# A change to a kernel

A Trainium2 kernel in raw Bass. Each change is traced through the code before it is run; then its result is given, and at the end why.

## The inputs

From the reference program:

~~~python
D_MODEL = 1024
BATCH = 1
SEQ = 512
DEPTH = 2
N_MIXERS = 2
MEM_LEN = 256
EPS = 1e-6
HG_HEADS = 8
HG_DIM = D_MODEL // HG_HEADS
HG_WIDTH = HG_HEADS * HG_DIM
HG_CHUNK = 64
GM_CHUNK = 128
GM_GROUPS = 8
GM_WIDTH = 2 * D_MODEL
GM_GROUP_DIM = GM_WIDTH // GM_GROUPS
XA_HEADS = 4
XA_DIM = D_MODEL // XA_HEADS
XA_WIDTH = XA_HEADS * XA_DIM
D_FF = 2816
N_HGRN = (DEPTH + 1) // 2
N_GMLP = DEPTH // 2
HG_IN = 4 * HG_WIDTH + XA_WIDTH
GM_IN = 2 * GM_WIDTH + XA_WIDTH
kernel_name = "hybrid_hgrn2_gmlp_memory_macaron"
_drawn_inputs = setup_inputs
def setup_inputs(seed: int = 0) -> dict:
    key = jax.random.key(seed)
    ks = iter(jax.random.split(key, 32))
    def nrm(shape, scale):
        return jax.random.normal(next(ks), shape, jnp.float32) * scale
    def gain(shape):
        return 1.0 + nrm(shape, 0.05)
    return {
        "x": nrm((BATCH, SEQ, D_MODEL), 1.0),
        "mem": nrm((BATCH, MEM_LEN, D_MODEL), 1.0),
        "mem_norm": gain((D_MODEL,)),
        "lb_logits": nrm((DEPTH + 1, HG_WIDTH), 0.1),
        "ffn1_norm": gain((DEPTH, D_MODEL)),
        "ffn1_w_in": nrm((DEPTH, D_MODEL, 2 * D_FF), D_MODEL ** -0.5),
        "ffn1_w_out": nrm((DEPTH, D_FF, D_MODEL), D_FF ** -0.5),
        "mix_norm": gain((DEPTH, D_MODEL)),
        "mem_w_kv": nrm((DEPTH, D_MODEL, 2 * XA_WIDTH), D_MODEL ** -0.5),
        "hgrn_w_in": nrm((N_HGRN, D_MODEL, HG_IN), D_MODEL ** -0.5),
        "hgrn_gnorm": gain((N_HGRN, HG_DIM)),
        "hgrn_w_out": nrm((N_HGRN, HG_WIDTH + XA_WIDTH, D_MODEL), (HG_WIDTH + XA_WIDTH) ** -0.5),
        "gmlp_w_in": nrm((N_GMLP, D_MODEL, GM_IN), D_MODEL ** -0.5),
        "gmlp_ln_g": gain((N_GMLP, GM_WIDTH)),
        "gmlp_ln_b": nrm((N_GMLP, GM_WIDTH), 0.02),
        "gmlp_w_s": nrm((N_GMLP, GM_GROUPS, GM_CHUNK, GM_CHUNK), GM_CHUNK ** -0.5),
        "gmlp_b_s": 1.0 + nrm((N_GMLP, GM_GROUPS, GM_CHUNK), 0.1),
        "gmlp_w_out": nrm((N_GMLP, GM_WIDTH + XA_WIDTH, D_MODEL), (GM_WIDTH + XA_WIDTH) ** -0.5),
        "ffn2_norm": gain((DEPTH, D_MODEL)),
        "ffn2_w_in": nrm((DEPTH, D_MODEL, 2 * D_FF), D_MODEL ** -0.5),
        "ffn2_w_out": nrm((DEPTH, D_FF, D_MODEL), D_FF ** -0.5),
        "final_norm": gain((D_MODEL,)),
    }
def setup_inputs(seed=0):
    import zlib
    import numpy as np
    out = dict(_drawn_inputs(seed))
    spreads = {}
    factors = {'mem_norm': 8.0,
     'lb_logits': 49.357,
     'gmlp_ln_g': 18.53,
     'gmlp_ln_b': 46.871,
     'hgrn_gnorm': 5.54,
     'gmlp_b_s': 6.622,
     'ffn2_norm': 6.035}
    for name, (base, spread) in spreads.items():
        noise = np.random.default_rng([zlib.crc32(name.encode()), seed]).standard_normal(out[name].shape)
        drawn = base * np.exp(spread * noise) if base else spread * noise
        out[name] = __import__('jax').numpy.asarray(drawn.astype(out[name].dtype))
    for name, factor in factors.items():
        out[name] = (out[name] * factor).astype(out[name].dtype)
    return out
~~~

## The kernel

This version passes the check below. Parts that the changes do not touch are left out, as marked.

~~~python
from contextlib import ExitStack
import numpy as np
import concourse.bass as bass
from concourse import mybir
from concourse.alu_op_type import AluOpType as ALU
F32 = mybir.dt.float32
F32R = mybir.dt.float32r
I32 = mybir.dt.int32
ACT = mybir.ActivationFunctionType
AX_X = mybir.AxisListType.X
P = 128
EPS = 1e-6
D = 1024
DB = D // P
T = 512
MEM = 256
MB = MEM // P
FF = 2816
FB = FF // P
HEADS = 8
CHUNK = 64
NCH = T // CHUNK
TB = T // P
GW = 2048
GB = GW // P
GROUPS = 8
XH = 4
# ... lines 28 to 38 stand in the diff
assert NROWS <= P
class Phase:
    quad = 0
    group = 0
    def __init__(self, units, groups):
        self.q0, self.g0 = Phase.quad, Phase.group
# ... lines 45 to 50 left out
def hybrid_trunk(nc, a, out):
# ... lines 52 to 54 left out
    for kind, units, groups in (("ffn_in", 44, 44), ("ffn_out", 24, 8), ("hgrn_in", 40, 40), ("hgrn_out", 16, 8),
                                ("ffn_in", 44, 44), ("ffn_out", 24, 8), ("ffn_in", 44, 44), ("ffn_out", 24, 8),
                                ("gmlp_in", 40, 40), ("gmlp_out", 24, 8), ("ffn_in", 44, 44), ("ffn_out", 24, 8)):
# ... lines 58 to 66 left out
    OUT_ROWS = {"ffn_out": [(0, 0, 8), (8, 8, 8), (16, 16, FB - 16)],
# ... lines 68 to 73 left out
    with ExitStack() as ctx:
        def sb(name, shape, dt=F32):
            return ctx.enter_context(nc.sbuf_tensor(name, shape, dt))
        sems = {}
        def sem(name):
            if name not in sems:
# ... lines 80 to 88 stand in the diff
        rstd = sb("rstd", [P, T])
        sq = sb("sq", [P, 2, T])
        tmp = sb("tmp", [P, 6, T])
        pair = sb("pair", [P, 2, T])
        bs_all = sb("bs_all", [P, GROUPS, P])
        q_row = sb("q_row", [P, P])
        small = sb("small", [P, 96])
        with nc.sbuf_tensor("h_hi", [P, DB, T], F32R) as h_hi, nc.sbuf_tensor("h_lo", [P, DB, T], F32R) as h_lo:
# ... lines 97 to 99 left out
        with nc.sbuf_tensor("act_hi", [P, 24, T], F32R) as act_hi, nc.sbuf_tensor("act_lo", [P, 24, T], F32R) as act_lo:
            pass
        work = sb("work", [P, 48, T])
        acc = [ctx.enter_context(nc.psum_tensor(f"acc{i}", [P, T], F32)) for i in range(LANES)]
        mix = [ctx.enter_context(nc.psum_tensor(f"mix{i}", [P, T], F32)) for i in range(4)]
        sq_sum, sq_one = sq[:, 0, :], sq[:, 1, :]
        mem_hi = act_hi[:, 0:4, :].rearrange("p b (k m) -> p (b k) m", k=2)
        mem_lo = act_lo[:, 0:4, :].rearrange("p b (k m) -> p (b k) m", k=2)
        mem_raw = work[:, 40:44, :].rearrange("p b t -> p (b t)").rearrange("p (mb c) -> p mb c", mb=MB)
        mem_g = work[:, 44:48, :].rearrange("p b (k m) -> p (b k) m", k=2)
        mem_junk = work[:, 36:38, :].rearrange("p b t -> p (b t)")
        x_raw = work[:, 16:24, :].rearrange("p b t -> p (b t)").rearrange("p (tb c) -> p tb c", tb=TB)
        vec_rows = work[:, 38, 0:P]
        def f32(ap):
            return ap.bitcast(F32)
        def loop(eng, lo, hi, body):
            if hi - lo == 1:
                body(lo)
            else:
                with eng.Fori(lo, hi) as it:
# ... lines 120 to 127 stand in the diff
        acc_read = sem("acc_read")
        xg_ready, h_hi_ready, h_lo_ready = sem("xg_ready"), sem("h_hi_ready"), sem("h_lo_ready")
        sq_ready, sq_sum_ready = sem("sq_ready"), sem("sq_sum_ready")
        ss_done, var_ready, std_ready, rstd_ready = (sem("ss_done"), sem("var_ready"), sem("std_ready"),
# ... lines 132 to 134 left out
        class Attention:
# ... lines 136 to 142 left out
            def load(self, pool):
                pool.wait_ge(unit_done, LANES * self.ph.q0)
# ... lines 145 to 242 left out
        class Hgrn:
# ... lines 244 to 254 left out
            def tensor(self, pe, h, j, finish):
# ... lines 256 to 276 left out
                if j == 1:
                    pe.wait_ge(sem("khat_t_ready"), n + 1)
                    pe.wait_ge(sem("v_t_ready"), n + 1)
                    for c in range(NCH - 1):
                        half, cols = slice(CHUNK * (c % 2), CHUNK * (c % 2 + 1)), pairs[c // 2]
                        bank = mix[3 * (c % 2)]
# ... lines 283 to 310 left out
                        dve.scalar_tensor_tensor(tmp[:, 5, :], mix[1][:], vecs[:, ROWS["hgrn_gnorm"]:ROWS["hgrn_gnorm"] + 1],
                                                 tmp[:, 5, :], ALU.mult, ALU.mult).then_inc(sem("o_scaled"), 1)
# ... lines 313 to 318 left out
                                          ALU.subtract).then_inc(sem("o_lo"), 1)
# ... lines 320 to 359 left out
                                           ALU.add).then_inc(sem("b_ready"), 1)
                    dve.wait_ge(sem("b_ready"), h + 1)
# ... lines 362 to 402 left out
                            act.wait_ge(sem("o_lo"), n)
                        act.activation(tmp[:, 4, :], mix[1][:], ACT.Square).then_inc(sem("o_squared"), 1)
                    if own:
                        act.wait_ge(sem("b_ready"), h + 1)
# ... lines 407 to 410 left out
            def pool(self, pool, h, j, own, mixer, finish):
# ... lines 412 to 426 left out
                if j == 1 and own:
# ... lines 428 to 431 left out
                    pool.tensor_tensor(self.q, tmp[:, 0, :], tmp[:, 1, :], ALU.mult).then_inc(sem("q_ready"), 1)
                if j == 2 and own:
                    pool.wait_ge(sem("f_exp"), h + 1)
                    stand_alone(pool)
                    pool.tensor_scalar(tmp[:, 3, :], tmp[:, 3, :], 1.0, None, ALU.add).then_inc(sem("f_den"), 1)
                    pool.wait_ge(sem("f_ready"), h + 1)
                    stand_alone(pool)
                    pool.tensor_scalar(self.k, tmp[:, 3, :], -1.0, 1.0, ALU.mult, ALU.add).then_inc(sem("k_ready"), 1)
                if j == 3 and own:
# ... lines 441 to 445 left out
                    pool.tensor_tensor(self.qdec, self.q, self.eb, ALU.mult).then_inc(sem("qdec_ready"), 1)
                    pool.wait_ge(sem("enb_ready"), h + 1)
                    pool.tensor_tensor(self.kinv, self.k, self.enb, ALU.mult).then_inc(sem("qdec_ready"), 1)
                    pool.wait_ge(sem("rest_exp"), h + 1)
                    pool.tensor_tensor(self.khat, self.k, tmp[:, 2, :], ALU.mult).then_inc(sem("khat_ready"), 1)
# ... lines 451 to 463 stand in the diff
                pool.affine_select(out=self.w_raw, in_=self.w_raw, compare_op=ALU.is_ge, fill=0.0, base=0,
                                   pattern=[[0, GROUPS], [-1, P]], channel_multiplier=1).then_inc(sem("ws_masked"), 1)
            def setup_tensor(self, pe, s):
# ... lines 467 to 567 left out
                dve.scalar_tensor_tensor(q_row[:], self.row_sums[:, g, :], vecs[:, bass.ds(ROWS["gmlp_ln_b"] + m, 1)],
                                         bs_all[:, g, :], ALU.mult, ALU.add).then_inc(sem("q_row_ready"), 1)
# ... lines 570 to 579 left out
            def mix_pool(self, pool, bt, j):
# ... lines 581 to 584 left out
                pool.tensor_tensor(t, t, work[:, 24 + m, :], ALU.mult).then_inc(sem("mix_prod"), 1)
            def mix_scalar(self, act, bt, j):
                m = LANES * bt + j
                act.wait_ge(sem("mix_prod"), m + 1)
                act.activation(act_hi[:, m, :], tmp[:, 4 + j % 2, :], ACT.Copy).then_inc(sem("mix_hi"), 1)
        v_stats_sb = sb("v_stats_sb", [P, TB, 4, 6])
        in_phases = [i for i, (kind, _) in enumerate(phases) if kind.endswith("_in")]
        mixes = {}
        for i, (kind, ph) in enumerate(phases):
            if kind == "hgrn_in":
                mixes[i] = (Attention(0, ph, 0, 24), Hgrn(ph))
            if kind == "gmlp_in":
                mixes[i] = (Attention(1, ph, 24, 32), Gmlp(ph))
# ... lines 598 to 607 stand in the diff
                return bass.ds(block * P, P)
            for layer in range(2):
                def kv_body(it, fresh=False):
                    for j in range(LANES):
                        load(4 * layer + it, j, kv_w[layer][:, :, cols(LANES * it + j)], fresh=fresh)
# ... lines 613 to 616 left out
            for kind, ph in phases:
# ... lines 618 to 640 left out
                else:
                    w = (ffn_w[n_ffn] if kind == "ffn_out" else hgrn_w if kind == "hgrn_out" else gmlp_w)[1]
                    rows = OUT_ROWS[kind]
# ... lines 644 to 649 left out
            out_v = out[0].rearrange("(tb p) c -> p tb c", p=P)
            for tb in range(TB):
                sp.wait_ge(sem("rows_by_vector" if tb % 2 == 0 else "rows_by_scalar"), tb // 2 + 1)
                sp.dma_start(out_v[:, tb, :], out_rows[:, tb, :]).then_inc(sem("stored"), 16)
            sp.wait_ge(sem("stored"), 16 * TB)
# ... lines 655 to 711 stand in the diff
            kv_turn(7, 3)
            h_parts = [(h_hi[:, k, :], h_lo[:, k, :]) for k in range(DB)]
            def in_unit(ph, s, it, j, first=False):
                def each(i):
                    pe.wait_ge(h_lo_ready, DB * s + i + 1)
                pe.wait_ge(acc_read, ph.g0 + LANES * it + j - 3)
                unit(ph.q0 + it, j, h_parts, acc[j][:], True, True, each if first and j == 0 else None)
                if first and j == 0:
                    if s == 0:
                        pe.wait_ge(sem("v_staged"), 32)
                    pe.wait_ge(sq_sum_ready, DB * (s + 1))
                    pe.matmul(mix[3][:], ones[:], sq_sum, start=True, stop=True).then_inc(ss_done, 1)
            s = n_ffn = 0
            for i, (kind, ph) in enumerate(phases):
# ... lines 726 to 765 left out
                else:
                    rows = OUT_ROWS[kind]
# ... lines 768 to 777 left out
                                        pe.wait_ge(sem("o_lo"), k + 1)
# ... lines 779 to 788 left out
                    def turn_out(it, g):
                        for gg in ([g - 1] if g else []) + ([g] if g == LANES - 1 else []):
                            m_ = LANES * it + gg
# ... lines 792 to 814 left out
            pe.wait_ge(sq_sum_ready, DB * (s + 1))
            pe.wait_ge(acc_read, Phase.group)
            for tb in range(TB):
                m = pe.matmul(acc[0][:, tb:tb + 1], sq_sum[:, tb * P:(tb + 1) * P], ones[:, 0:1], start=True, stop=True)
            m.then_inc(ss_done, 1)
        @block.vector
# ... lines 821 to 872 stand in the diff
            def h_rest(s, m_, t):
                dve.wait_ge(h_hi_ready, DB * s + m_ + 1)
                dve.tensor_tensor(h_lo[:, m_, :], t, f32(h_hi[:, m_, :]), ALU.subtract).then_inc(h_lo_ready, 1)
            def kv_body(it, first=False):
                def take(j):
                    dve.wait_ge(unit_done, LANES * it + j + 1)
# ... lines 879 to 896 stand in the diff
                dve.wait_ge(std_ready, s + 1)
                dve.reciprocal(rstd[:], rstd[:]).then_inc(rstd_ready, 1)
                dve.wait_ge(rstd_ready, s + 1)
            s = n_ffn = 0
            for i, (kind, ph) in enumerate(phases):
                if kind == "ffn_in":
# ... lines 903 to 906 left out
                    def body(it, first=False):
                        f0 = FB * n_ffn + 2 * it
                        def gate(j):
                            dve.wait_ge(unit_done, LANES * (ph.q0 + it) + j + 1)
                            dve.tensor_tensor(tmp[:, j, :], acc[j][:], rstd[:], ALU.mult).then_inc(acc_read, 1)
                        def up(j):
                            gate(j)
                            dve.wait_ge(acc_read, ph.g0 + LANES * it + j + 1)
                            dve.wait_ge(silu_done, f0 + j // 2 + 1)
                            dve.tensor_tensor(tmp[:, j, :], tmp[:, j, :], tmp[:, j - 1, :], ALU.mult).then_inc(prod_done, 1)
                        def rest(j):
                            f = 2 * it + j // 2
# ... lines 919 to 925 stand in the diff
                        gate(0)
                        lo(ph.q0 + it, 3)
                        up(1)
# ... lines 929 to 934 stand in the diff
                    loop(dve, 1, FB // 2, body)
# ... lines 936 to 985 stand in the diff
                    loop(dve, 2, 4, u_body)
                else:
                    rows = OUT_ROWS[kind]
                    nr = len(rows)
# ... lines 990 to 992 left out
                    def body(it, beside=None, last=False):
                        def take(g):
                            m_, t = LANES * it + g, tmp[:, 4 + g % 2, :]
                            dve.wait_ge(unit_done, LANES * (ph.q0 + nr * it + nr - 1) + g + 1)
                            dve.scalar_tensor_tensor(x[:, m_, :], acc[g][:], scale, x[:, m_, :], ALU.mult,
                                                     ALU.add).then_inc(acc_read, 1)
                            dve.wait_ge(acc_read, ph.g0 + m_ + 1)
                            if final and m_ >= 2:
                                dve.wait_ge(sem("out_turned"), m_ - 1)
                            gained(s, m_, t)
                            if not final:
# ... lines 1004 to 1015 stand in the diff
                        def beside(u):
                            if u < LANES:
                                hg.vector(dve, HEADS, u, False, True, True)
                            if u == LANES:
                                hg.vector(dve, HEADS + 1, 0, False, False, True)
# ... lines 1021 to 1040 left out
            dve.tensor_scalar(fin, acc[0][:, 0:TB], 1.0 / D, EPS, ALU.mult, ALU.add).then_inc(var_ready, 1)
            dve.wait_ge(std_ready, s + 1)
            dve.reciprocal(fin, fin).then_inc(rstd_ready, 1)
            dve.wait_ge(rstd_ready, s + 1)
            dve.wait_ge(sem("out_staged"), DB)
            for tb in (0, 2):
                dve.tensor_scalar(out_rows[:, tb, :], out_rows[:, tb, :], fin[:, tb:tb + 1], None,
# ... lines 1048 to 1071 stand in the diff
            def kv_body(it, first=False):
                def take(q, j, first):
# ... lines 1074 to 1095 stand in the diff
            s = n_ffn = 0
            for i, (kind, ph) in enumerate(phases):
                if kind == "ffn_in":
                    def body(it, first=False):
                        f0 = FB * n_ffn + 2 * it
                        def silu(j):
                            act.wait_ge(acc_read, ph.g0 + LANES * it + j + 1)
                            act.activation(tmp[:, j, :], tmp[:, j, :], ACT.Silu).then_inc(silu_done, 1)
# ... lines 1104 to 1110 stand in the diff
                        silu(0)
                        hi(ph.q0 + it, 3)
# ... lines 1113 to 1152 stand in the diff
                            if j == 1:
# ... lines 1154 to 1168 stand in the diff
                    loop(act, 2, 4, u_body)
                else:
                    nr = len(OUT_ROWS[kind])
                    s += 1
                    final = s == len(in_phases)
                    def body(it, beside=None, last=False):
                        def take(g):
                            m_, t = LANES * it + g, tmp[:, 4 + g % 2, :]
                            if not final:
                                h_top(s, m_, t)
                            else:
                                act.wait_ge(sem("out_turned"), m_ + 1)
                                act.activation(out_rows[:, :, m_ * P:(m_ + 1) * P],
                                               mix[g][:].rearrange("p (tb c) -> p tb c", tb=TB),
# ... lines 1183 to 1195 stand in the diff
                    if kind == "hgrn_out":
                        hg = mixes[i - 1][1]
                        def beside(u):
# ... lines 1199 to 1219 left out
            for tb in (1, 3):
                act.activation(out_rows[:, tb, :], out_rows[:, tb, :], ACT.Copy,
                               scale=fin[:, tb:tb + 1]).then_inc(sem("rows_by_scalar"), 1)
        @block.gpsimd
# ... lines 1224 to 1237 stand in the diff
            pool.memset(small[:, 40:41], EPS).then_inc(sem("consts"), 1)
            mask, restart = pair[:, 0, :].bitcast(I32), pair[:, 1, :]
            pool.memset(mask, 1).then_inc(sem("masks"), 1)
# ... lines 1241 to 1251 left out
            def squares(s, m_, source, count):
                pool.wait_ge(source, count)
                if not (type(m_) is int and m_ == 0 and s == 0):
                    pool.wait_ge(sq_sum_ready, DB * s + m_)
                pool.tensor_tensor(sq_one, x[:, m_, :], x[:, m_, :], ALU.mult).then_inc(sq_ready, 1)
                pool.wait_ge(sq_ready, DB * s + m_ + 1)
                pool.tensor_tensor(sq_sum, sq_sum, sq_one, ALU.add).then_inc(sq_sum_ready, 1)
            def store_k(q, j):
                pool.wait_ge(acc_read, LANES * q + j + 1)
                stand_alone(pool)
                pool.dma_start(k_scratch[LANES * q + j], tmp[:, j, 0:MEM]).then_inc(sem(f"k_stored{j}"), 16)
            def store_v(q, j):
# ... lines 1264 to 1274 stand in the diff
                    if j:
                        store_v(it, j - 1)
            kv_body(0, first=True)
            loop(pool, 1, 8, kv_body)
            store_v(7, 3)
            s = 0
            for i, (kind, ph) in enumerate(phases):
                if kind == "hgrn_in":
# ... lines 1283 to 1291 left out
                    loop(pool, 2, HEADS, body)
                    for j in range(LANES):
                        hg.pool(pool, HEADS, j, False, True, True)
                    hg.pool(pool, HEADS + 1, 0, False, False, True)
# ... lines 1296 to 1307 stand in the diff
                    if kind == "gmlp_out":
                        pool.wait_ge(sem("mix_lo"), GB)
                    pool.memset(sq_sum, 0.0).then_inc(sem("sq_zeroed"), 1)
                    pool.wait_ge(sem("sq_zeroed"), s)
                    def body(it):
                        for g in range(LANES):
                            m_ = LANES * it + g
# ... lines 1315 to 1331 left out
    for i, (shape, dtype) in enumerate(_OUTS):
# ... lines 1333 to 1337 left out
~~~

## The check

Each version is built for the chip and then run in the instruction-level simulator with its race detector on. The run must end, and the outputs must be finite and agree with the reference within bounds. A version can fail by a data race, a semaphore race, a deadlock, NaN or inf, wrong values, a read of memory that it has not written, or a refusal by the build. The simulator fills memory that was never written with NaN and refuses most reads of bytes that still belong to an earlier tile.

## Change 1, to the kernel above

~~~diff
--- before.py
+++ after.py
@@ -28,11 +28,11 @@
 XSCALE = 256 ** -0.5
 KU = 8
 LANES = 4
+VECTORS = (("mem_norm", DB), ("ffn1_norm", 2 * DB), ("mix_norm", 2 * DB), ("ffn2_norm", 2 * DB),
+           ("final_norm", DB), ("lb_logits", 3 * DB), ("hgrn_gnorm", 1), ("gmlp_ln_g", GB), ("gmlp_ln_b", GB))
 ROWS = {}
 _at = 0
-for _name, _n in (("mem_norm", DB), ("ffn1_norm", 2 * DB), ("mix_norm", 2 * DB), ("ffn2_norm", 2 * DB),
-                  ("final_norm", DB), ("lb_logits", 3 * DB), ("hgrn_gnorm", 1), ("gmlp_ln_g", GB),
-                  ("gmlp_ln_b", GB)):
+for _name, _n in VECTORS:
     ROWS[_name] = _at
     _at += _n
 NROWS = _at
@@ -80,9 +80,10 @@
                 sems[name] = ctx.enter_context(nc.semaphore(name))
             return sems[name]
         x = sb("x", [P, DB, T])
-        raw = sb("raw", [P, LANES, KU, P])
-        w_hi = sb("w_hi", [P, 2, KU, P], F32R)
-        w_lo = sb("w_lo", [P, 2, KU, P], F32R)
+        with nc.sbuf_tensor("raw", [P, LANES, KU, P], F32) as raw:
+            pass
+        w_lo = sb("w_lo", [P, LANES, KU, P], F32R)
+        w_hi = sb("w_hi", [P, LANES, KU, P], F32R)
         ident = sb("ident", [P, P])
         ones = sb("ones", [P, P])
         vecs = sb("vecs", [P, NROWS])
@@ -120,8 +121,8 @@
                     body(it)
         def stand_alone(eng):
             eng.sem_inc(sem("wait_passed"), 1)
-        def nxt(q, j):
-            return (q, j + 1) if j + 1 < LANES else (q + 1, 0)
+        def ahead(q, j):
+            return (q, j + 2) if j + 2 < LANES else (q + 1, j - 2)
         w_loaded = [sem(f"w_loaded{j}") for j in range(LANES)]
         w_hi_ready, w_lo_ready = sem("w_hi_ready"), sem("w_lo_ready")
         unit_done = sem("unit_done")
@@ -451,13 +452,14 @@
         class Gmlp:
             def __init__(self, phase):
                 self.ph = phase
-                self.w_raw = work[:, 14:16, :].rearrange("p b (k s) -> p (b k) s", s=P)
+                self.w_raw = pair[:].rearrange("p b (k s) -> p (b k) s", s=P)
                 self.w_turned = pair[:].rearrange("p b (k s) -> p (b k) s", s=P)
                 self.row_sums = sq[:].rearrange("p b (k s) -> p (b k) s", s=P)
                 self.mean_var = small[:, 48:56].rearrange("p (n z) -> p n z", z=2)
                 self.v_rstd = small[:, 56:60]
             def setup_pool(self, pool):
-                pool.wait_ge(unit_done, LANES * self.ph.q0)
+                pool.wait_ge(sem("o_lo"), HEADS)
+                pool.wait_ge(sem("b_ready"), HEADS)
                 pool.dma_start(self.w_raw, a["gmlp_w_s"][0].rearrange("g t s -> t g s")).then_inc(sem("ws_loaded"), 16)
                 pool.dma_start(bs_all[:], a["gmlp_b_s"][0:1].to_broadcast([P, GROUPS, P])).then_inc(sem("bs_loaded"), 16)
                 pool.wait_ge(sem("ws_loaded"), 16)
@@ -598,10 +600,11 @@
         block = ctx.enter_context(nc.Block())
         @block.sync
         def _(sp):
-            sp.dma_start(mem_raw, a["mem"][0].rearrange("(mb p) c -> p mb c", p=P)).then_inc(sem("mem_loaded"), 16)
+            for mb in range(MB):
+                sp.dma_start(mem_raw[:, mb, :], a["mem"][0, mb * P:(mb + 1) * P, :]).then_inc(sem(f"mem_loaded{mb}"), 16)
             def load(q, j, src, nkb=KU, fresh=False):
                 if not fresh:
-                    sp.wait_ge(w_lo_ready, LANES * q + j - 3)
+                    sp.wait_ge(unit_done, LANES * q + j - 3)
                     stand_alone(sp)
                 sp.dma_start(raw[:, j, 0:nkb, :], src).then_inc(w_loaded[j], 16)
             def cols(block):
@@ -655,57 +658,64 @@
         @block.tensor
         def _(pe):
             pe.wait_ge(sem("consts"), 4)
-            pe.wait_ge(sem("rows_loaded"), 16 * 9)
-            pe.transpose(mix[3][:, 0:NROWS], vec_rows[0:NROWS, :], ident[0:NROWS, 0:NROWS]).then_inc(sem("vecs_turned"), 1)
-            pe.wait_ge(sem("mem_normed"), MB)
-            for kb in range(DB):
-                if kb == 6:
-                    pe.wait_ge(sem("vecs_ready"), 1)
-                for mb in range(MB):
+            for mb in range(MB):
+                pe.wait_ge(sem(f"mem_loaded{mb}"), 16)
+                for kb in range(DB):
                     m = pe.transpose(mix[kb // 2][:, (kb % 2) * MEM + mb * P:(kb % 2) * MEM + (mb + 1) * P],
                                      mem_raw[:, mb, kb * P:(kb + 1) * P], ident[:])
-                if kb % 2:
-                    m.then_inc(sem("mem_turned"), 1)
-            pe.wait_ge(sem("x_loaded"), 16)
-            for m_ in range(DB):
-                if m_ == LANES:
-                    pe.wait_ge(sem("mem_gained"), DB)
-                bank = acc[m_] if m_ < LANES else mix[m_ - LANES]
+                    if mb == MB - 1 and kb % 2:
+                        m.then_inc(sem("mem_turned"), 1)
+            pe.wait_ge(sem("rows_loaded"), 16 * 9)
+            pe.transpose(acc[2][:, 0:NROWS], vec_rows[0:NROWS, :], ident[0:NROWS, 0:NROWS]).then_inc(sem("vecs_turned"), 1)
+            pe.wait_ge(sem("mem_rstd_wide"), MB)
+            for mb in range(MB):
+                m = pe.matmul(acc[3][:, mb * P:(mb + 1) * P], tmp[:, 5, mb * P:(mb + 1) * P], ident[:], start=True,
+                              stop=True)
+            m.then_inc(sem("mem_rstd_row"), 1)
+            def turn_x(u):
+                if u == 0:
+                    pe.wait_ge(sem("x_loaded"), 16)
+                if u >= 2:
+                    pe.wait_ge(sem("x_ready"), u - 1)
                 for tb in range(TB):
-                    m = pe.transpose(bank[:, tb * P:(tb + 1) * P], x_raw[:, tb, m_ * P:(m_ + 1) * P], ident[:])
+                    m = pe.transpose(mix[2 + u % 2][:, tb * P:(tb + 1) * P], x_raw[:, tb, u * P:(u + 1) * P], ident[:])
                 m.then_inc(sem("x_turned"), 1)
             def unit(q, j, operands, bank, start, stop, each=None):
                 pe.wait_ge(w_lo_ready, LANES * q + j + 1)
-                w = j % 2
                 last = len(operands) - 1
                 for i, (hi, lo) in enumerate(operands):
                     if each:
                         each(i)
-                    pe.matmul(bank, w_hi[:, w, i, :], hi, start=(start and i == 0), stop=False)
-                    pe.matmul(bank, w_hi[:, w, i, :], lo, start=False, stop=False)
-                    m = pe.matmul(bank, w_lo[:, w, i, :], hi, start=False, stop=(stop and i == last))
+                    pe.matmul(bank, w_hi[:, j, i, :], hi, start=(start and i == 0), stop=False)
+                    pe.matmul(bank, w_hi[:, j, i, :], lo, start=False, stop=False)
+                    m = pe.matmul(bank, w_lo[:, j, i, :], hi, start=False, stop=(stop and i == last))
                 m.then_inc(unit_done, 1)
             mem_parts = [(mem_hi[:, k, :], mem_lo[:, k, :]) for k in range(DB)]
             def kv_turn(q, j, first=False):
                 n = LANES * q + j
                 pe.wait_ge(acc_read, n + 1)
-                if not first:
-                    pe.wait_ge(sem("v_staged"), n - 3)
+                if not (first and j < 2):
+                    pe.wait_ge(sem("v_staged"), n - 1)
                 for mb in range(MB):
-                    m = pe.transpose(mix[j][:, mb * P:(mb + 1) * P], tmp[:, j, mb * P:(mb + 1) * P], ident[:])
+                    m = pe.transpose(mix[j % 2][:, mb * P:(mb + 1) * P], tmp[:, j, mb * P:(mb + 1) * P], ident[:])
                 m.then_inc(sem("kv_turned"), 1)
             def kv_body(it, first=False):
                 for j in range(LANES):
                     if first and j == 0:
                         pe.wait_ge(sem("mem_lo_ready"), 1)
-                        pe.wait_ge(sem("x_ready"), DB)
+                    if first and j == 2:
+                        pe.wait_ge(sem("vecs_ready"), 1)
+                    if first and j == 3:
+                        pe.wait_ge(sem("mem_rstd_ready"), 1)
                     if not first:
                         pe.wait_ge(acc_read, LANES * it + j - 3)
                     unit(it, j, mem_parts, acc[j][:, 0:MEM], True, True)
                     if j:
                         kv_turn(it, j - 1, first)
                     elif not first:
-                        kv_turn(it - 1, 3, False) if type(it) is not int or it > 1 else kv_turn(0, 3, True)
+                        kv_turn(it - 1, 3)
+                    if type(it) is int and it < 2:
+                        turn_x(LANES * it + j)
             kv_body(0, first=True)
             kv_body(1)
             loop(pe, 2, 8, kv_body)
@@ -821,52 +831,54 @@
         def _(dve):
             def lo(q, j):
                 dve.wait_ge(w_hi_ready, LANES * q + j + 1)
-                dve.tensor_tensor(w_lo[:, j % 2], raw[:, j], f32(w_hi[:, j % 2]), ALU.subtract).then_inc(w_lo_ready, 1)
-            dve.wait_ge(sem("mem_squared"), MB)
-            mss = small[:, 60:62]
-            dve.tensor_scalar(mss, mss, 1.0 / D, EPS, ALU.mult, ALU.add).then_inc(sem("mem_var"), 1)
-            dve.wait_ge(sem("mem_std"), 1)
-            dve.reciprocal(mss, mss).then_inc(sem("mem_rstd"), 1)
-            dve.wait_ge(sem("mem_rstd"), 1)
-            for mb in range(MB):
-                dve.tensor_scalar(mem_raw[:, mb, :], mem_raw[:, mb, :], mss[:, mb:mb + 1], None,
-                                  ALU.mult).then_inc(sem("mem_normed"), 1)
+                dve.tensor_tensor(w_lo[:, j], raw[:, j], f32(w_hi[:, j]), ALU.subtract).then_inc(w_lo_ready, 1)
             dve.wait_ge(sem("vecs_turned"), 1)
-            dve.tensor_copy(vecs[:], mix[3][:, 0:NROWS]).then_inc(sem("vecs_ready"), 1)
+            dve.tensor_copy(vecs[:], acc[2][:, 0:NROWS]).then_inc(sem("vecs_ready"), 1)
             dve.wait_ge(sem("vecs_ready"), 1)
             for kb in range(DB):
                 dve.wait_ge(sem("mem_turned"), kb // 2 + 1)
                 g = ROWS["mem_norm"] + kb
                 dve.tensor_scalar(mem_g[:, kb, :], mix[kb // 2][:, (kb % 2) * MEM:(kb % 2 + 1) * MEM], vecs[:, g:g + 1],
                                   None, ALU.mult).then_inc(sem("mem_gained"), 1)
-            for m_ in range(LANES):
-                dve.wait_ge(sem("x_turned"), m_ + 1)
-                dve.tensor_copy(x[:, m_, :], acc[m_][:]).then_inc(sem("x_ready"), 1)
+            lo(0, 0)
             dve.wait_ge(sem("mem_hi_ready"), 1)
             dve.tensor_tensor(mem_lo, mem_g, f32(mem_hi), ALU.subtract).then_inc(sem("mem_lo_ready"), 1)
-            lo(0, 0)
-            for m_ in range(LANES, DB):
-                dve.wait_ge(sem("x_turned"), m_ + 1)
-                dve.tensor_copy(x[:, m_, :], mix[m_ - LANES][:]).then_inc(sem("x_ready"), 1)
-            lg = [vecs[:, ROWS["lb_logits"] + DB * i:ROWS["lb_logits"] + DB * (i + 1)] for i in range(3)]
-            top, e = small[:, 64:72], [small[:, 72 + 8 * i:80 + 8 * i] for i in range(3)]
-            dve.tensor_tensor(top, lg[0], lg[1], ALU.max).then_inc(sem("lb_step"), 1)
-            dve.wait_ge(sem("lb_step"), 1)
-            dve.tensor_tensor(top, top, lg[2], ALU.max).then_inc(sem("lb_step"), 1)
-            dve.wait_ge(sem("lb_step"), 2)
-            for i in range(3):
-                dve.tensor_tensor(e[i], lg[i], top, ALU.subtract).then_inc(sem("lb_shifted"), 1)
-            dve.wait_ge(sem("lb_exp"), 1)
-            dve.tensor_tensor(top, e[0], e[1], ALU.add).then_inc(sem("lb_step"), 1)
-            dve.wait_ge(sem("lb_step"), 3)
-            dve.tensor_tensor(top, top, e[2], ALU.add).then_inc(sem("lb_step"), 1)
-            dve.wait_ge(sem("lb_step"), 4)
-            dve.reciprocal(top, top).then_inc(sem("lb_step"), 1)
-            dve.wait_ge(sem("lb_step"), 5)
-            dve.tensor_tensor(small[:, 24:32], e[0], top, ALU.mult).then_inc(sem("lb_step"), 1)
-            dve.wait_ge(sem("lb_step"), 6)
-            dve.tensor_scalar(small[:, 32:40], small[:, 24:32], -1.0, 1.0, ALU.mult, ALU.add).then_inc(sem("lb_step"), 1)
-            dve.wait_ge(sem("lb_step"), 7)
+            lo(0, 1)
+            mss = small[:, 60:62]
+            dve.wait_ge(sem("mem_squared"), MB)
+            dve.tensor_scalar(mss, mss, 1.0 / D, EPS, ALU.mult, ALU.add).then_inc(sem("mem_var"), 1)
+            dve.wait_ge(sem("mem_std"), 1)
+            dve.reciprocal(mss, mss).then_inc(sem("mem_rstd"), 1)
+            dve.wait_ge(sem("mem_rstd"), 1)
+            for mb in range(MB):
+                dve.tensor_scalar(tmp[:, 5, mb * P:(mb + 1) * P], ones[:], mss[:, mb:mb + 1], None,
+                                  ALU.mult).then_inc(sem("mem_rstd_wide"), 1)
+            dve.wait_ge(sem("mem_rstd_row"), 1)
+            dve.tensor_copy(rstd[:, 0:MEM], acc[3][:, 0:MEM]).then_inc(sem("mem_rstd_ready"), 1)
+            dve.wait_ge(sem("mem_rstd_ready"), 1)
+            def take_x(u):
+                dve.wait_ge(sem("x_turned"), u + 1)
+                dve.tensor_copy(x[:, u, :], mix[2 + u % 2][:]).then_inc(sem("x_ready"), 1)
+            def lower_bounds():
+                lg = [vecs[:, ROWS["lb_logits"] + DB * i:ROWS["lb_logits"] + DB * (i + 1)] for i in range(3)]
+                top, e = small[:, 64:72], [small[:, 72 + 8 * i:80 + 8 * i] for i in range(3)]
+                dve.tensor_tensor(top, lg[0], lg[1], ALU.max).then_inc(sem("lb_step"), 1)
+                dve.wait_ge(sem("lb_step"), 1)
+                dve.tensor_tensor(top, top, lg[2], ALU.max).then_inc(sem("lb_step"), 1)
+                dve.wait_ge(sem("lb_step"), 2)
+                for i in range(3):
+                    dve.tensor_tensor(e[i], lg[i], top, ALU.subtract).then_inc(sem("lb_shifted"), 1)
+                dve.wait_ge(sem("lb_exp"), 1)
+                dve.tensor_tensor(top, e[0], e[1], ALU.add).then_inc(sem("lb_step"), 1)
+                dve.wait_ge(sem("lb_step"), 3)
+                dve.tensor_tensor(top, top, e[2], ALU.add).then_inc(sem("lb_step"), 1)
+                dve.wait_ge(sem("lb_step"), 4)
+                dve.reciprocal(top, top).then_inc(sem("lb_step"), 1)
+                dve.wait_ge(sem("lb_step"), 5)
+                dve.tensor_tensor(small[:, 24:32], e[0], top, ALU.mult).then_inc(sem("lb_step"), 1)
+                dve.wait_ge(sem("lb_step"), 6)
+                dve.tensor_scalar(small[:, 32:40], small[:, 24:32], -1.0, 1.0, ALU.mult, ALU.add).then_inc(sem("lb_step"), 1)
+                dve.wait_ge(sem("lb_step"), 7)
             def gained(s, m_, t):
                 g = GAINS[s] + m_
                 dve.tensor_scalar(t, x[:, m_, :], vecs[:, bass.ds(g, 1)], None, ALU.mult).then_inc(xg_ready, 1)
@@ -879,18 +891,23 @@
                     if not first:
                         dve.wait_ge(sem(f"k_stored{j}"), 16 * it)
                         dve.wait_ge(sem("kv_turned"), LANES * it + j - 3)
-                    dve.tensor_copy(tmp[:, j, 0:MEM], acc[j][:, 0:MEM]).then_inc(acc_read, 1)
+                    dve.tensor_tensor(tmp[:, j, 0:MEM], acc[j][:, 0:MEM], rstd[:, 0:MEM], ALU.mult).then_inc(acc_read, 1)
+                    if type(it) is int and it < 2:
+                        take_x(LANES * it + j)
                 for j in range(LANES):
-                    lo(*nxt(it, j))
                     if j:
                         take(j - 1)
                     if j == 1:
+                        dve.wait_ge(sem("x_ready"), it + 1)
                         gained(0, it, tmp[:, 4, :])
                     if j == 2:
                         h_rest(0, it, tmp[:, 4, :])
+                    lo(*ahead(it, j))
                 take(3)
             kv_body(0, first=True)
-            loop(dve, 1, 8, kv_body)
+            kv_body(1)
+            lower_bounds()
+            loop(dve, 2, 8, kv_body)
             def norm_stats(s):
                 dve.wait_ge(ss_done, s + 1)
                 dve.tensor_scalar(rstd[:], mix[3][:], 1.0 / D, EPS, ALU.mult, ALU.add).then_inc(var_ready, 1)
@@ -919,7 +936,6 @@
                             dve.wait_ge(act_hi_ready, f0 + j // 2 + 1)
                             dve.tensor_tensor(act_lo[:, f, :], tmp[:, j, :], f32(act_hi[:, f, :]),
                                               ALU.subtract).then_inc(act_lo_ready, 1)
-                        lo(ph.q0 + it, 1)
                         lo(ph.q0 + it, 2)
                         if first:
                             norm_stats(s)
@@ -929,6 +945,7 @@
                         lo(ph.q0 + it + 1, 0)
                         rest(1)
                         gate(2)
+                        lo(ph.q0 + it + 1, 1)
                         up(3)
                         rest(3)
                     body(0, first=True)
@@ -936,50 +953,50 @@
                 elif kind == "hgrn_in":
                     att, hg = mixes[i]
                     for u in range(12):
-                        lo(*nxt(ph.q0 + u // LANES, u % LANES))
                         if u == 1:
                             norm_stats(s)
                         att.vector(dve, u)
                         if u >= 8:
                             hg.vector(dve, 0, u - 8, True, False, False)
+                        lo(*ahead(ph.q0 + u // LANES, u % LANES))
                     def body(h, finish=True):
                         for j in range(LANES):
-                            lo(*nxt(ph.q0 + 2 + h, j))
                             hg.vector(dve, h, j, True, True, finish)
+                            lo(*ahead(ph.q0 + 2 + h, j))
                     body(1, finish=False)
                     loop(dve, 2, HEADS, body)
                 elif kind == "gmlp_in":
                     att, gm = mixes[i]
                     for u in range(12):
-                        lo(*nxt(ph.q0 + u // LANES, u % LANES))
                         if u == 1:
                             norm_stats(s)
                         gm.setup_vector(dve, u)
                         att.vector(dve, u)
                         if u >= 8:
                             gm.v_vector(dve, 0, u - 8, first=True)
+                        lo(*ahead(ph.q0 + u // LANES, u % LANES))
                     def v_body(it):
                         for j in range(LANES):
-                            lo(*nxt(ph.q0 + 2 + it, j))
                             gm.v_vector(dve, it, j)
                             gm.v_stats(dve, it, j)
+                            lo(*ahead(ph.q0 + 2 + it, j))
                     loop(dve, 1, 4, v_body)
                     for j in range(LANES):
-                        lo(*nxt(ph.q0 + 6, j))
                         if j == 0:
                             gm.v_vector(dve, 4, 0)
                         else:
                             gm.u_vector(dve, 0, j - 1)
                         gm.v_stats(dve, 4, j)
+                        lo(*ahead(ph.q0 + 6, j))
                     gm.v_stats_end(dve)
                     gm.u_vector(dve, 0, 3)
                     def u_body(it):
                         for j in range(LANES):
-                            lo(*nxt(ph.q0 + 6 + it, j))
                             gm.norm_vector(dve, it - 1, j)
                             if j:
                                 gm.u_vector(dve, it, j - 1)
                                 gm.mix_vector(dve, it - 1, j - 1)
+                            lo(*ahead(ph.q0 + 6 + it, j))
                         gm.u_vector(dve, it, 3)
                         gm.mix_vector(dve, it - 1, 3)
                     u_body(1)
@@ -1004,12 +1021,12 @@
                                 h_rest(s, m_, t)
                         for r in range(nr):
                             for g in range(LANES):
-                                if not (last and r == nr - 1 and g == LANES - 1):
-                                    lo(*nxt(ph.q0 + nr * it + r, g))
                                 if beside:
                                     beside(LANES * r + g)
                                 if r == nr - 1 and g:
                                     take(g - 1)
+                                if not (last and r == nr - 1 and g >= 2):
+                                    lo(*ahead(ph.q0 + nr * it + r, g))
                         take(3)
                     if kind == "hgrn_out":
                         hg = mixes[i - 1][1]
@@ -1048,24 +1065,27 @@
                                   ALU.mult).then_inc(sem("rows_by_vector"), 1)
         @block.scalar
         def _(act):
+            at = 0
+            for name, n in VECTORS:
+                v = a[name]
+                flat = v if len(v.shape) == 1 else v.rearrange("l c -> (l c)")
+                act.dma_start(vec_rows[at:at + n, :], flat.rearrange("(r c) -> r c", c=P)).then_inc(sem("rows_loaded"), 16)
+                at += n
             act.dma_start(x_raw, a["x"][0].rearrange("(tb p) c -> p tb c", p=P)).then_inc(sem("x_loaded"), 16)
-            def hi(q, j, fresh=False, q_int=None):
+            def hi(q, j):
                 act.wait_ge(w_loaded[j], 16 * (q + 1))
-                if not fresh:
-                    act.wait_ge(unit_done, LANES * q + j - 1)
-                act.activation(w_hi[:, j % 2], raw[:, j], ACT.Copy).then_inc(w_hi_ready, 1)
-            act.wait_ge(sem("mem_loaded"), 16)
+                act.activation(w_hi[:, j], raw[:, j], ACT.Copy).then_inc(w_hi_ready, 1)
             for mb in range(MB):
+                act.wait_ge(sem(f"mem_loaded{mb}"), 16)
                 act.activation(mem_junk, mem_raw[:, mb, :], ACT.Square,
                                accum_out=small[:, 60 + mb:61 + mb]).then_inc(sem("mem_squared"), 1)
                 act.wait_ge(sem("mem_squared"), mb + 1)
+            hi(0, 0)
+            act.wait_ge(sem("mem_gained"), DB)
+            act.activation(mem_hi, mem_g, ACT.Copy).then_inc(sem("mem_hi_ready"), 1)
+            hi(0, 1)
             act.wait_ge(sem("mem_var"), 1)
             act.activation(small[:, 60:62], small[:, 60:62], ACT.Sqrt).then_inc(sem("mem_std"), 1)
-            hi(0, 0, fresh=True)
-            act.wait_ge(sem("mem_gained"), DB)
-            act.activation(mem_hi, mem_g, ACT.Copy).then_inc(sem("mem_hi_ready"), 1)
-            act.wait_ge(sem("lb_shifted"), 3)
-            act.activation(small[:, 72:96], small[:, 72:96], ACT.Exp).then_inc(sem("lb_exp"), 1)
             def h_top(s, m_, t):
                 act.wait_ge(xg_ready, DB * s + m_ + 1)
                 act.activation(h_hi[:, m_, :], t, ACT.Copy).then_inc(h_hi_ready, 1)
@@ -1074,22 +1094,24 @@
                     act.wait_ge(sem("kv_turned"), LANES * q + j + 1)
                     if not first:
                         act.wait_ge(sem(f"kv_stored{j}"), 16 * q)
-                    act.activation(tmp[:, j, MEM:2 * MEM], mix[j][:, 0:MEM], ACT.Copy).then_inc(sem("v_staged"), 1)
+                    act.activation(tmp[:, j, MEM:2 * MEM], mix[j % 2][:, 0:MEM], ACT.Copy).then_inc(sem("v_staged"), 1)
                 for j in range(LANES):
-                    hi(*nxt(it, j), fresh=(first and j == 0))
                     if j == 1:
                         h_top(0, it, tmp[:, 4, :])
                         if not first:
                             take(it - 1, 3, type(it) is int and it == 1)
                     if j >= 2:
                         take(it, j - 2, first)
+                    hi(*ahead(it, j))
                 take(it, 2, first)
             kv_body(0, first=True)
             kv_body(1)
+            act.wait_ge(sem("lb_shifted"), 3)
+            act.activation(small[:, 72:96], small[:, 72:96], ACT.Exp).then_inc(sem("lb_exp"), 1)
             loop(act, 2, 8, kv_body)
             act.wait_ge(sem("kv_turned"), 32)
             act.wait_ge(sem("kv_stored3"), 16 * 7)
-            act.activation(tmp[:, 3, MEM:2 * MEM], mix[3][:, 0:MEM], ACT.Copy).then_inc(sem("v_staged"), 1)
+            act.activation(tmp[:, 3, MEM:2 * MEM], mix[1][:, 0:MEM], ACT.Copy).then_inc(sem("v_staged"), 1)
             def root(s):
                 act.wait_ge(var_ready, s + 1)
                 act.activation(rstd[:], rstd[:], ACT.Sqrt).then_inc(std_ready, 1)
@@ -1104,7 +1126,6 @@
                         def top(j):
                             act.wait_ge(prod_done, f0 + j // 2 + 1)
                             act.activation(act_hi[:, 2 * it + j // 2, :], tmp[:, j, :], ACT.Copy).then_inc(act_hi_ready, 1)
-                        hi(ph.q0 + it, 1)
                         hi(ph.q0 + it, 2)
                         if first:
                             root(s)
@@ -1113,40 +1134,40 @@
                         top(1)
                         hi(ph.q0 + it + 1, 0)
                         silu(2)
+                        hi(ph.q0 + it + 1, 1)
                         top(3)
                     body(0, first=True)
                     loop(act, 1, FB // 2, body)
                 elif kind == "hgrn_in":
                     att, hg = mixes[i]
                     for u in range(12):
-                        hi(*nxt(ph.q0 + u // LANES, u % LANES))
                         if u == 1:
                             root(s)
                         att.scalar(act, u)
                         if u >= 8:
                             hg.scalar(act, 0, u - 8, True, False, False)
+                        hi(*ahead(ph.q0 + u // LANES, u % LANES))
                     def body(h, finish=True):
                         for j in range(LANES):
-                            hi(*nxt(ph.q0 + 2 + h, j))
                             hg.scalar(act, h, j, True, True, finish)
+                            hi(*ahead(ph.q0 + 2 + h, j))
                     body(1, finish=False)
                     loop(act, 2, HEADS, body)
                 elif kind == "gmlp_in":
                     att, gm = mixes[i]
                     for u in range(12):
-                        hi(*nxt(ph.q0 + u // LANES, u % LANES))
                         if u == 1:
                             root(s)
                         att.scalar(act, u)
                         if u >= 8:
                             gm.v_scalar(act, 0, u - 8, first=True)
+                        hi(*ahead(ph.q0 + u // LANES, u % LANES))
                     def v_body(it):
                         for j in range(LANES):
-                            hi(*nxt(ph.q0 + 2 + it, j))
                             gm.v_scalar(act, it, j)
+                            hi(*ahead(ph.q0 + 2 + it, j))
                     loop(act, 1, 4, v_body)
                     for j in range(LANES):
-                        hi(*nxt(ph.q0 + 6, j))
                         if j == 0:
                             gm.v_scalar(act, 4, 0)
                         else:
@@ -1154,15 +1175,16 @@
                                 act.wait_ge(sem("v_blk_turned"), GB)
                                 act.activation(work[:, GB - 1, :], mix[1][:], ACT.Copy).then_inc(sem("v_stored"), 1)
                             gm.u_scalar(act, 0, j - 1)
+                        hi(*ahead(ph.q0 + 6, j))
                     act.wait_ge(sem("v_var"), 1)
                     act.activation(gm.v_rstd, gm.v_rstd, ACT.Sqrt).then_inc(sem("v_std"), 1)
                     gm.u_scalar(act, 0, 3)
                     def u_body(it):
                         for j in range(LANES):
-                            hi(*nxt(ph.q0 + 6 + it, j))
                             if j:
                                 gm.u_scalar(act, it, j - 1)
                                 gm.mix_scalar(act, it - 1, j - 1)
+                            hi(*ahead(ph.q0 + 6 + it, j))
                         gm.u_scalar(act, it, 3)
                         gm.mix_scalar(act, it - 1, 3)
                     u_body(1)
@@ -1183,13 +1205,13 @@
                                                ACT.Copy).then_inc(sem("out_staged"), 1)
                         for r in range(nr):
                             for g in range(LANES):
-                                if not (last and r == nr - 1 and g == LANES - 1):
-                                    hi(*nxt(ph.q0 + nr * it + r, g))
                                 if beside:
                                     beside(LANES * r + g)
                                 late = 2 if final else 1
                                 if r == nr - 1 and g >= late:
                                     take(g - late)
+                                if not (last and r == nr - 1 and g >= 2):
+                                    hi(*ahead(ph.q0 + nr * it + r, g))
                         if final:
                             take(2)
                         take(3)
@@ -1224,14 +1246,6 @@
         def _(pool):
             pool.memset(ident[:], 0.0).then_inc(sem("consts"), 1)
             pool.memset(ones[:], 1.0).then_inc(sem("consts"), 1)
-            at = 0
-            for name, n in (("mem_norm", DB), ("ffn1_norm", 2 * DB), ("mix_norm", 2 * DB), ("ffn2_norm", 2 * DB),
-                            ("final_norm", DB), ("lb_logits", 3 * DB), ("hgrn_gnorm", 1), ("gmlp_ln_g", GB),
-                            ("gmlp_ln_b", GB)):
-                v = a[name]
-                flat = v if len(v.shape) == 1 else v.rearrange("l c -> (l c)")
-                pool.dma_start(vec_rows[at:at + n, :], flat.rearrange("(r c) -> r c", c=P)).then_inc(sem("rows_loaded"), 16)
-                at += n
             pool.wait_ge(sem("consts"), 2)
             pool.affine_select(out=ident[:], in_=ident[:], compare_op=ALU.not_equal, fill=1.0, base=0,
                                pattern=[[-1, P]], channel_multiplier=1).then_inc(sem("consts"), 1)
@@ -1264,11 +1278,11 @@
                 pool.wait_ge(sem("v_staged"), LANES * q + j + 1)
                 stand_alone(pool)
                 pool.dma_start(v_scratch[LANES * q + j], tmp[:, j, MEM:2 * MEM]).then_inc(sem(f"kv_stored{j}"), 16)
-            pool.wait_ge(sem("x_ready"), DB)
             def kv_body(it, first=False):
                 for j in range(LANES):
+                    if j == 3:
+                        squares(0, it, sem("x_ready"), it + 1)
                     if j == 0:
-                        squares(0, it, sem("x_ready"), DB)
                         if not first:
                             store_v(it - 1, 3)
                     store_k(it, j)
@@ -1296,12 +1310,13 @@
                 elif kind == "gmlp_in":
                     att, gm = mixes[i]
                     att.load(pool)
-                    gm.setup_pool(pool)
                     def body(bt):
                         for j in range(LANES):
                             gm.mix_pool(pool, bt, j)
                     loop(pool, 0, 4, body)
                 elif not kind.endswith("_in"):
+                    if kind == "hgrn_out":
+                        mixes[in_phases[4]][1].setup_pool(pool)
                     s += 1
                     pool.wait_ge(ss_done, s)
                     pool.wait_ge(sem("sq_zeroed"), s - 1) if s > 1 else None
~~~

### Trace

1. The diff in order.
- `VECTORS` names the old tuple.
- `raw` is released at once. `w_lo` (4 lanes) takes its bytes, and `w_hi` grows to 4 lanes.
- `nxt` becomes `ahead`, two units forward.
- Gmlp `w_raw` moves from `work[14:16]` to `pair`. `setup_pool` waits on `o_lo` and `b_ready`.
- The SP queue loads mem in halves, and `load` waits on `unit_done`.
- PE start: memory transposes come first, `acc[2]` takes vecs, `acc[3]` a rstd row, `mix[2..3]` the x turns, `mix[j % 2]` the kv turns.
- DVE start: memory scaling moves into the kv evacuation, and `take_x` and `lower_bounds` move.
- `lo`/`hi` calls are re-placed in all phases.
- ACT issues the row loads. Pool squares at j == 3 and runs `setup_pool` in hgrn_out.

2. Space. Before: raw 4·8·128·4 = 16384 B, w_hi 8192, w_lo 8192, 32768 in all. After: w_lo over raw 16384 and w_hi 16384, again 32768. `w_lo` is the next allocation after raw's release and has raw's size, so lane j of each covers the same bytes.

3. Is lane reuse ordered? `load(q,j)` waits `unit_done >= 4q+j-3`, the end of unit (q-1,j). For (1,0) that is 1, for (5,2) it is 19 = 4·4+2+1. That unit was the last reader of w_hi[j] and w_lo[j]. ACT's `hi` waits `w_loaded[j]` 16(q+1), which follows the load, so the end of unit (q-1,j), all that `hi` needs now that `w_hi` has four lanes, is implied without the dropped `unit_done` wait. DVE's `lo` waits `w_hi_ready`, hence ACT has finished reading raw before it is overwritten. The subtraction writes each element over its own input; the Trainium skill gives `tensor_tensor` no 2-port mode, so the split halves of a 2-port mode do not arise. For six-block rows, slots 6 and 7 hold old finite residues that `unit` does not multiply. One DMA at a time is outstanding per `w_loaded[j]`. This closes.

4. Is every unit converted once and in order? Start: (0,0), (0,1). kv step (it,j) gives (it,j+2) or (it+1,j-2); the last, (7,3), gives (8,1). ffn gives 2, 3, next 0, next 1. The 12-step loops, bodies and out phases continue by `ahead`. `last` with g >= 2 omits exactly the two units past the end. ACT follows the same order. Between the steps of one body other than ffn's, `lo(u+2)` after step u sits where `nxt(u+1)` sat before step u+1, so there only boundaries of bodies and phases move.

5. Can a boundary deadlock? In ffn, `lo(next,1)` follows `gate(2)`; ACT's `hi(next,1)` follows `silu(2)`, which needs only gate(2). Its load needs unit (q,1), long done. In an out phase, `lo(ahead 3)` precedes `take(3)`; ACT's matching `hi` follows its take(2), or take(1) when final, for which DVE has already done the needed take. In gmlp, `v_stats_end` now follows `lo(q+7,1)`, while ACT issues that `hi` before waiting for `v_var`. No cycle.

6. Startup. PE writes mix[kb//2], mb outer; the increment at mb == 1, kb odd gives `mem_turned` 1..4 with both halves complete. DVE waits `kb // 2 + 1`. Rows: nine loads, `16 * 9`; NROWS = 121. PE then waits `mem_rstd_wide` 2. DVE reaches it through `vecs_ready`, gains, lo(0,0), mem_lo, lo(0,1), mem_var and mem_std. ACT offers hi(0,0), mem_hi, hi(0,1), Sqrt in matching order. No cycle. `ones` reaches DVE through `vecs_turned`, behind PE's `consts` 4.

7. Is the delayed scale right? `tmp[:,5]` holds rstd[k] in row k for all columns, and multiplying by identity gives out[m,n] = rstd[n]. kv output has memory positions on the free axis, with column mb·128+n, so `acc * rstd[:, 0:MEM]` is the same normalisation moved past the sum. The second `start=True` in acc[3] clears bits, not data, as the Trainium skill's PSUM page says, and nothing accumulates there. The multiply has one PSUM input. rstd is rewritten only by `norm_stats` and ACT's `root`, after kv. Units 2 and 3 wait `vecs_ready` and `mem_rstd_ready` before reusing acc[2], acc[3].

8. kv turns on two banks. Unit n writes mix[n%2] after `v_staged >= n-1`, meaning unit n-2 has been read. n=2 waits 1, n=3 waits 2, n=31 waits 30. The first kv_turn(0,3) gets 2 from ACT's first body. ACT reads mix[j%2], and the final read is mix[1] for j=3. This agrees.

9. x turns. u = 4·it+j runs 0..7 on mix[2+u%2]; u=2 waits x_ready 1, u=7 waits 6. The first writes to mix[2], mix[3] follow DVE's gains through `mem_lo_ready`. DVE take_x(u) at step u+1 needs PE step u, whose kv_turn(u-1) needs acc_read u, already given at DVE step u. `gained(0,0)` waits x_ready 1 after take_x(0); for it=1 it waits 2, and all eight are ready before it=2. ACT's h_top(0) follows. x_raw is work[16:24]; mem_hi is work[0:4] and mem_lo work[24:28], so x_raw survives two kv bodies. Pool squares wait `it + 1`, the exact block.

10. Could `lower_bounds` stall? DVE waits `lb_exp` after kv_body(1). ACT gets there after take(1,2), which needs kv_turned 7, which needs acc_read 7 and v_staged 5. All precede DVE's block. small[24:40] and [64:96] miss the mss columns 60:62.

11. Is `pair` free when gmlp weights land? Mask and restart sit there. `b_ready` 8 follows the own-head scans, and `o_lo` 8 follows the last head's work, issued at `u == LANES` of hgrn_out as `hg.vector(dve, HEADS + 1, ...)`. Exact mask readers are left out. Could Pool's early wait deadlock? Its hg.pool calls for HEADS and HEADS+1 come before, and o_lo 8 needs nothing of the later squares. `in_phases` is [0,2,4,6,8,10], so index 4 selects phase 8, the gmlp_in entry.

12. w_raw and w_turned now coincide. The question is whether a copy of group g may overwrite an unturned group. The setup_tensor and setup_vector lines are left out; with equal slot order and a copy waiting for its transpose, each slot is read before it is written. Nothing printed contradicts that. gmlp already kept w_turned in pair beside attention.

13. Removed waits: the single `mem_loaded`, `mem_normed` and the pool's up-front `x_ready` wait for DB have no printed survivor. ACT still issues x_raw's load, and the vec_rows bytes, work[38], meet no mem buffer.

14. Weighing. No certain fault was found. The riskiest access is the DMA into raw lane j over w_lo lane j, closed by `sp.wait_ge(unit_done, LANES * q + j - 3)`. What remains is the unseen mask and restart readers and the slot order of the gmlp transposes. The forecast is a pass.

Verdict before the run: it passes the check (chance of passing: 82 in 100).

### Result

The version read memory that it had not written, or went out of bounds.

~~~text
RuntimeError: Attempt to read data for sbuf tensor raw (id: 7) accessed memory that's potentially conflicting with
  - w_lo (line 76, 
~~~

## Trying a fix

Step 3 holds the access but clears it. In `ffn_out`, `(16, 16, FB - 16)` loads 6 of 8 blocks into lane j of `raw`, yet `hi` and `lo` read all of `raw[:, j]`; slots 6 and 7 still belong to `w_lo`, which the cut message names. Both reads must take the loaded count.

~~~diff
--- before.py
+++ after.py
@@ -830,7 +830,8 @@
         @block.vector
         def _(dve):
-            def lo(q, j):
+            def lo(q, j, nkb=KU):
                 dve.wait_ge(w_hi_ready, LANES * q + j + 1)
-                dve.tensor_tensor(w_lo[:, j], raw[:, j], f32(w_hi[:, j]), ALU.subtract).then_inc(w_lo_ready, 1)
+                dve.tensor_tensor(w_lo[:, j, 0:nkb, :], raw[:, j, 0:nkb, :], f32(w_hi[:, j, 0:nkb, :]),
+                                  ALU.subtract).then_inc(w_lo_ready, 1)
             dve.wait_ge(sem("vecs_turned"), 1)
             dve.tensor_copy(vecs[:], acc[2][:, 0:NROWS]).then_inc(sem("vecs_ready"), 1)
@@ -1027,5 +1028,5 @@
                                     take(g - 1)
                                 if not (last and r == nr - 1 and g >= 2):
-                                    lo(*ahead(ph.q0 + nr * it + r, g))
+                                    lo(*ahead(ph.q0 + nr * it + r, g), nkb=OUT_ROWS[kind][(r + g // 2) % nr][2])
                         take(3)
                     if kind == "hgrn_out":
@@ -1073,7 +1074,7 @@
                 at += n
             act.dma_start(x_raw, a["x"][0].rearrange("(tb p) c -> p tb c", p=P)).then_inc(sem("x_loaded"), 16)
-            def hi(q, j):
+            def hi(q, j, nkb=KU):
                 act.wait_ge(w_loaded[j], 16 * (q + 1))
-                act.activation(w_hi[:, j], raw[:, j], ACT.Copy).then_inc(w_hi_ready, 1)
+                act.activation(w_hi[:, j, 0:nkb, :], raw[:, j, 0:nkb, :], ACT.Copy).then_inc(w_hi_ready, 1)
             for mb in range(MB):
                 act.wait_ge(sem(f"mem_loaded{mb}"), 16)
@@ -1212,5 +1213,5 @@
                                     take(g - late)
                                 if not (last and r == nr - 1 and g >= 2):
-                                    hi(*ahead(ph.q0 + nr * it + r, g))
+                                    hi(*ahead(ph.q0 + nr * it + r, g), nkb=OUT_ROWS[kind][(r + g // 2) % nr][2])
                         if final:
                             take(2)
~~~

`ahead` keeps row r for g of 0 or 1 and moves to the next row for 2 or 3, so `(r + g // 2) % nr` picks the converted unit's row; past the last row it wraps to row 0 of 8 blocks. Semaphore counts and space stay. Risks are that the left-out `OUT_ROWS` entries keep their count elsewhere, and that the first fault hid another, such as the unseen readers of `pair`. A pass is likelier than not. Chance of passing: 82 in 100.

The patched version passed the check.

The pass bears out the cause and that `hi` and `lo` were the reads at fault. The patch cures it: both now touch only the loaded slots, with no wait added and nothing of the change given up. The patch took the third field of the left-out `OUT_ROWS` entries for a block count, a likely reading that the pass agrees with. Neither half of the edit was tested alone, and the patched version was not run on a chip.

## Why change 1 failed

The rule comes from the check, which refuses most reads of bytes that still belong to an earlier tile. A write under a tensor's own name takes its bytes back, and only for the slots it covers. Before the change `raw` had its own bytes, with older weights in the slots that a short load skips.

A chip has no such ownership check. The leftovers are finite residues, and `unit` multiplies only the listed operands; the ffn_out operand list is not printed. If that list ends at the loaded blocks, the products are the same with and without the patch, and what the patch removes is the read that the check refuses.

The trace in hindsight. Step 3 went wrong where it ends "This closes." Its remark that "slots 6 and 7 hold old finite residues that `unit` does not multiply" is about values. It found the exact bytes and asked only whether their values reach a result. The reader that matters here is not `unit` but `act.activation(w_hi[:, j], raw[:, j], ACT.Copy)`, and `lo` after it.

Setting three printed lines side by side would have shown it: the write `raw[:, j, 0:nkb, :]`, the row `(16, 16, FB - 16)`, and the eight-slot read.

Step 14 repeated the error, naming the DMA over `w_lo` as the riskiest access and closing it by order alone; that `unit_done` wait orders the lane's reuse but does not cover slots the DMA skips. The recounted sums in steps 2, 3, 6 and 8 hold.

To carry over. When a change lays one buffer over another under a different name, compare for each load size the slots rewritten under the read's name with the slots read. Where the slots that a partial load skips were last written under the other name, most full-width reads of them, `hi`'s and `lo`'s here included, fail this check even if the extra values are never used.
